# Limit on how many layer-A output-projection operands are split before the layer-A input tiles are released

A Trainium2 kernel in Tile, reviewed for correctness before it was run.

## The reference

~~~python
import math
import jax, jax.numpy as jnp
from jax import lax
import numpy as np
D_MODEL = 2048
BATCH = 1
SEQ = 512
DEPTH = 2
DEC_BATCH = 8
DEC_SEQ = 4
PAST_LEN = 512
PAGE_SIZE = 128
DH = 128
H_A = D_MODEL // (2 * DH)
HKV = 2
GRP = H_A // HKV
L_CMP = 32
D_CMP = 16
CMP_R = L_CMP // D_CMP
CMP_HID = 2 * DH
L_SEL = 64
N_TOP = 16
WINDOW = 512
Q_BLOCK = 64
N_KV_SLOTS = 4
H_B = 4
DK_B = D_MODEL // (4 * H_B)
DV_B = D_MODEL // (2 * H_B)
GLA_LR = 16
GLA_GATE_NORM = 16.0
DK_C = 128
H_C = D_MODEL // DK_C
DV_C = D_MODEL // H_C
REC_CHUNK = 16
N_A_LAYERS = (DEPTH + 1) // 2
N_C_LAYERS = DEPTH // 2
EPS = 1e-6
FORCE_SCORE = 1e9
A_SIZES = (H_A * DH, 6 * HKV * DH, 3 * H_A, H_A * DH, H_B * DK_B, H_B * DK_B, H_B * DV_B, GLA_LR, H_B * DV_B)
C_SIZES = (H_C * DK_C, H_C * DK_C, H_C * DV_C, H_C * DV_C)
kernel_name = 'nsa_gla_hgrn2_hybrid_step'
def split_cols(a, sizes):
    return jnp.split(a, np.cumsum(sizes)[:-1].tolist(), axis=-1)
def rmsnorm(x, w):
    xf = x.astype(jnp.float32)
    y = xf * lax.rsqrt(jnp.mean(xf * xf, axis=-1, keepdims=True) + EPS)
    return (y * w.astype(jnp.float32)).astype(x.dtype)
def masked_softmax(s, mask):
    s = jnp.where(mask, s.astype(jnp.float32), -jnp.inf)
    m = jnp.max(s, axis=-1, keepdims=True)
    m = jnp.where(jnp.isfinite(m), m, 0.0)
    e = jnp.where(mask, jnp.exp(s - m), 0.0)
    return e / jnp.maximum(jnp.sum(e, axis=-1, keepdims=True), 1e-30)
def gated_recurrence(q, k, v, log_a, s0):
    B_, T, H, _ = q.shape
    V = v.shape[-1]
    c = math.gcd(T, REC_CHUNK)
    n = T // c
    f32 = jnp.float32
    def blocks(a):
        return a.astype(f32).reshape(B_, n, c, H, a.shape[-1]).transpose(1, 0, 3, 2, 4)
    causal = jnp.tril(jnp.ones((c, c), dtype=bool))[None, None, :, :, None]
    def step(s, xs):
        qc, kc, vc, gc = xs
        b = jnp.cumsum(gc, axis=2)
        decay = jnp.exp(jnp.where(causal, b[:, :, :, None, :] - b[:, :, None, :, :], -jnp.inf))
        att = jnp.einsum('bhik,bhijk,bhjk->bhij', qc, decay, kc)
        o = jnp.einsum('bhij,bhjv->bhiv', att, vc) + jnp.einsum('bhik,bhkv->bhiv', qc * jnp.exp(b), s)
        b_last = b[:, :, -1:, :]
        s = jnp.exp(b_last)[:, :, 0, :, None] * s + jnp.einsum('bhjk,bhjv->bhkv', kc * jnp.exp(b_last - b), vc)
        return s, o
    s_fin, o = lax.scan(step, s0.astype(f32), (blocks(q), blocks(k), blocks(v), blocks(log_a)))
    o = o.transpose(1, 0, 3, 2, 4).reshape(B_, T, H, V)
    return o.astype(v.dtype), s_fin.astype(s0.dtype)
def compress_blocks(x, pe, w1, b1, w2):
    B_, L = x.shape[:2]
    n_str = L // D_CMP
    nc = n_str - CMP_R + 1
    s = x[:, :n_str * D_CMP].reshape(B_, n_str, D_CMP, HKV, DH)
    w1r = w1.reshape(CMP_R, D_CMP, DH, CMP_HID)
    u = jnp.einsum('bnphd,rpde->rbnhe', s, w1r)
    h = b1 + jnp.einsum('rpd,rpde->e', pe.reshape(CMP_R, D_CMP, DH), w1r)
    for r in range(CMP_R):
        h = h + u[r, :, r:r + nc]
    return jax.nn.gelu(h) @ w2
def nsa_attend(q, gates, kv, win_kv, q_start, win_base, cmp_pe, cmp_w1, cmp_b1, cmp_w2):
    B_, Tq = q.shape[:2]
    L = kv.shape[1]
    scale = DH ** -0.5
    kc = compress_blocks(kv[:, :, 0], cmp_pe[0], cmp_w1[0], cmp_b1[0], cmp_w2[0])
    vc = compress_blocks(kv[:, :, 1], cmp_pe[1], cmp_w1[1], cmp_b1[1], cmp_w2[1])
    nc = kc.shape[1]
    ns = -(-L // L_SEL)
    def sel_blocks(a):
        a = jnp.pad(a, ((0, 0), (0, ns * L_SEL - L), (0, 0), (0, 0)))
        return a.reshape(B_, ns, L_SEL, HKV, DH).transpose(0, 3, 1, 2, 4)
    ks_all = sel_blocks(kv[:, :, 2])
    vs_all = sel_blocks(kv[:, :, 3])
    c_start = np.arange(nc)[:, None] * D_CMP
    s_start = np.arange(ns)[None, :] * L_SEL
    overlap = np.clip(np.minimum(c_start + L_CMP, s_start + L_SEL) - np.maximum(c_start, s_start), 0, None)
    cmp_to_sel = jnp.asarray(overlap / D_CMP, dtype=jnp.float32)
    cmp_end = jnp.asarray(np.arange(nc) * D_CMP + L_CMP - 1, dtype=jnp.int32)
    blk = jnp.arange(ns, dtype=jnp.int32)
    n_top = min(N_TOP, ns)
    qb = math.gcd(Tq, Q_BLOCK)
    nq = Tq // qb
    sel_off = jnp.arange(L_SEL, dtype=jnp.int32)
    win_off = jnp.arange(WINDOW + qb, dtype=jnp.int32) - WINDOW
    g_idx = jnp.arange(HKV, dtype=jnp.int32)[None, :, None]
    def chunk(args):
        qx, gx, bi, t0 = args
        tpos = t0 + jnp.arange(qb, dtype=jnp.int32)
        qg = qx.reshape(qb, HKV, GRP, DH)
        s = jnp.einsum('qgrd,cgd->qgrc', qg, kc[bi]) * scale
        p_c = masked_softmax(s, (cmp_end[None, :] <= tpos[:, None])[:, None, None, :])
        o_c = jnp.einsum('qgrc,cgd->qgrd', p_c, vc[bi])
        imp = jnp.einsum('qgrc,cs->qgs', p_c, cmp_to_sel)
        cur = (tpos // L_SEL)[:, None]
        valid = blk[None, :] <= cur
        forced = (blk[None, :] == 0) | (blk[None, :] == cur) | (blk[None, :] == cur - 1)
        score = jnp.where(valid[:, None, :], jnp.where(forced[:, None, :], FORCE_SCORE, imp), -jnp.inf)
        _, top = lax.top_k(score, n_top)
        ks = ks_all[bi][g_idx, top]
        vs = vs_all[bi][g_idx, top]
        kpos = (top[..., None] * L_SEL + sel_off).reshape(qb, HKV, 1, n_top * L_SEL)
        s = jnp.einsum('qgrd,qgnkd->qgrnk', qg, ks).reshape(qb, HKV, GRP, n_top * L_SEL) * scale
        p_s = masked_softmax(s, kpos <= tpos[:, None, None, None])
        o_s = jnp.einsum('qgrm,qgmd->qgrd', p_s, vs.reshape(qb, HKV, n_top * L_SEL, DH))
        wk = lax.dynamic_slice_in_dim(win_kv[bi], t0 - WINDOW - win_base, WINDOW + qb, axis=0)
        wpos = t0 + win_off
        wmask = (wpos[None, :] >= 0) & (wpos[None, :] <= tpos[:, None]) & (wpos[None, :] > tpos[:, None] - WINDOW)
        s = jnp.einsum('qgrd,kgd->qgrk', qg, wk[:, 0]) * scale
        p_w = masked_softmax(s, wmask[:, None, None, :])
        o_w = jnp.einsum('qgrk,kgd->qgrd', p_w, wk[:, 1])
        gx = gx.reshape(qb, HKV, GRP, 3)
        o = gx[..., 0:1] * o_c + gx[..., 1:2] * o_s + gx[..., 2:3] * o_w
        return o.reshape(qb, H_A, DH).astype(qx.dtype)
    bi = jnp.repeat(jnp.arange(B_, dtype=jnp.int32), nq)
    t0 = q_start + jnp.tile(jnp.arange(nq, dtype=jnp.int32) * qb, B_)
    out = lax.map(chunk, (q.reshape(B_ * nq, qb, H_A, DH), gates.reshape(B_ * nq, qb, H_A, 3), bi, t0))
    return out.reshape(B_, Tq, H_A * DH)
def layer_a(x, norm_w, w_in, gla_w2, gla_b, gla_gn, cmp_pe, cmp_w1, cmp_b1, cmp_w2, w_out,
            past_kv, win_buf, gla_s0, q_start):
    B_, T, _ = x.shape
    h = rmsnorm(x, norm_w)
    q, kv, g_br, z_a, q_b, k_b, v_b, lr_b, z_b = split_cols(h @ w_in, A_SIZES)
    q = q.reshape(B_, T, H_A, DH)
    kv = kv.reshape(B_, T, 6, HKV, DH)
    gates = jax.nn.sigmoid(g_br.astype(jnp.float32)).reshape(B_, T, H_A, 3)
    new_rows = kv[:, :, :N_KV_SLOTS]
    new_win = kv[:, :, N_KV_SLOTS:]
    if past_kv is None:
        full = new_rows
        keep = min(WINDOW, T)
        win_state = new_win[:, T - keep:]
        win_kv = jnp.pad(new_win, ((0, 0), (WINDOW, 0), (0, 0), (0, 0), (0, 0)))
        win_base = -WINDOW
    else:
        full = jnp.concatenate([past_kv, new_rows], axis=1)
        buf = jnp.concatenate([win_buf, new_win], axis=1)
        wb = win_buf.shape[1]
        win_state = buf[:, buf.shape[1] - wb:]
        win_kv = jnp.pad(buf, ((0, 0), (WINDOW - wb, 0), (0, 0), (0, 0), (0, 0)))
        win_base = q_start - WINDOW
    o_a = nsa_attend(q, gates, full, win_kv, q_start, win_base, cmp_pe, cmp_w1, cmp_b1, cmp_w2) * jax.nn.silu(z_a)
    log_a = jax.nn.log_sigmoid((lr_b @ gla_w2 + gla_b).astype(jnp.float32)) / GLA_GATE_NORM
    o_b, s_b = gated_recurrence(q_b.reshape(B_, T, H_B, DK_B) * (DK_B ** -0.5),
                                k_b.reshape(B_, T, H_B, DK_B),
                                v_b.reshape(B_, T, H_B, DV_B),
                                log_a.reshape(B_, T, H_B, DK_B), gla_s0)
    o_b = rmsnorm(o_b, gla_gn).reshape(B_, T, H_B * DV_B) * jax.nn.silu(z_b)
    y = x + jnp.concatenate([o_a, o_b], axis=-1) @ w_out
    return y, new_rows, win_state, s_b
def layer_c(x, layer_idx, norm_w, w_in, lb_logits, gn, w_out, s0):
    B_, T, _ = x.shape
    h = rmsnorm(x, norm_w)
    q, f, i, z = split_cols(h @ w_in, C_SIZES)
    prob = jax.nn.softmax(lb_logits.astype(jnp.float32), axis=0)
    lb = jnp.cumsum(prob, axis=0)[layer_idx] - prob[0]
    log_f = jnp.logaddexp(jnp.log(lb), jnp.log1p(-lb) + jax.nn.log_sigmoid(f.astype(jnp.float32)))
    k = -jnp.expm1(log_f)
    o, s = gated_recurrence(jax.nn.silu(q).reshape(B_, T, H_C, DK_C), k.reshape(B_, T, H_C, DK_C),
                            i.reshape(B_, T, H_C, DV_C), log_f.reshape(B_, T, H_C, DK_C), s0)
    o = rmsnorm(o, gn).reshape(B_, T, H_C * DV_C) * jax.nn.silu(z)
    return x + o @ w_out, s
def setup_inputs(seed: int = 0) -> dict:
    key = jax.random.key(seed)
    ks = jax.random.split(key, 24)
    n_pages = PAST_LEN // PAGE_SIZE
    n_used = DEC_BATCH * n_pages
    n_pool = n_used + n_used // 4
    wb = min(WINDOW, PAST_LEN)
    def nrm(k, shape, s):
        return s * jax.random.normal(k, shape, jnp.float32)
    a_out_in = H_A * DH + H_B * DV_B
    return {
        'x_prompt': nrm(ks[0], (BATCH, SEQ, D_MODEL), 1.0),
        'x_sample': nrm(ks[1], (DEC_BATCH, DEC_SEQ, D_MODEL), 1.0),
        'cache_kv': nrm(ks[2], (N_A_LAYERS, n_pool, PAGE_SIZE, N_KV_SLOTS, HKV, DH), 1.0),
        'cache_win': nrm(ks[3], (N_A_LAYERS, DEC_BATCH, wb, 2, HKV, DH), 1.0),
        'state_gla': nrm(ks[4], (N_A_LAYERS, DEC_BATCH, H_B, DK_B, DV_B), 1.0),
        'state_hgrn': nrm(ks[5], (N_C_LAYERS, DEC_BATCH, H_C, DK_C, DV_C), 0.5),
        'page_table': jax.random.permutation(ks[6], n_pool)[:n_used].reshape(DEC_BATCH, n_pages).astype(jnp.int32),
        'a_norm': 1.0 + nrm(ks[7], (N_A_LAYERS, D_MODEL), 0.02),
        'a_w_in': nrm(ks[8], (N_A_LAYERS, D_MODEL, sum(A_SIZES)), D_MODEL ** -0.5),
        'a_gla_w2': nrm(ks[9], (N_A_LAYERS, GLA_LR, H_B * DK_B), GLA_LR ** -0.5),
        'a_gla_b': nrm(ks[10], (N_A_LAYERS, H_B * DK_B), 0.1),
        'a_gla_gn': 1.0 + nrm(ks[11], (N_A_LAYERS, DV_B), 0.02),
        'a_cmp_pe': nrm(ks[12], (N_A_LAYERS, 2, L_CMP, DH), 0.1),
        'a_cmp_w1': nrm(ks[13], (N_A_LAYERS, 2, L_CMP * DH, CMP_HID), (L_CMP * DH) ** -0.5),
        'a_cmp_b1': nrm(ks[14], (N_A_LAYERS, 2, CMP_HID), 0.02),
        'a_cmp_w2': nrm(ks[15], (N_A_LAYERS, 2, CMP_HID, DH), CMP_HID ** -0.5),
        'a_w_out': nrm(ks[16], (N_A_LAYERS, a_out_in, D_MODEL), a_out_in ** -0.5),
        'c_norm': 1.0 + nrm(ks[17], (N_C_LAYERS, D_MODEL), 0.02),
        'c_w_in': nrm(ks[18], (N_C_LAYERS, D_MODEL, sum(C_SIZES)), D_MODEL ** -0.5),
        'c_lb_logits': nrm(ks[19], (DEPTH, H_C * DK_C), 0.5),
        'c_gn': 1.0 + nrm(ks[20], (N_C_LAYERS, DV_C), 0.02),
        'c_w_out': nrm(ks[21], (N_C_LAYERS, H_C * DV_C, D_MODEL), (H_C * DV_C) ** -0.5),
        'final_norm': 1.0 + nrm(ks[22], (D_MODEL,), 0.02),
    }
def reference(x_prompt, x_sample, cache_kv, cache_win, state_gla, state_hgrn, page_table,
              a_norm, a_w_in, a_gla_w2, a_gla_b, a_gla_gn, a_cmp_pe, a_cmp_w1, a_cmp_b1, a_cmp_w2, a_w_out,
              c_norm, c_w_in, c_lb_logits, c_gn, c_w_out, final_norm):
    n_seq, n_pages = page_table.shape
    past_len = n_pages * cache_kv.shape[2]
    def run(x, sample):
        rows_l, win_l, gla_l, hg_l = [], [], [], []
        for l in range(DEPTH):
            if l % 2 == 0:
                a = l // 2
                if sample:
                    past = cache_kv[a][page_table].reshape(n_seq, past_len, N_KV_SLOTS, HKV, DH)
                    buf, s0, q_start = cache_win[a], state_gla[a], past_len
                else:
                    past, buf, q_start = None, None, 0
                    s0 = jnp.zeros((x.shape[0], H_B, DK_B, DV_B), x.dtype)
                x, rows, win, sg = layer_a(x, a_norm[a], a_w_in[a], a_gla_w2[a], a_gla_b[a], a_gla_gn[a],
                                           a_cmp_pe[a], a_cmp_w1[a], a_cmp_b1[a], a_cmp_w2[a], a_w_out[a],
                                           past, buf, s0, q_start)
                rows_l.append(rows)
                win_l.append(win)
                gla_l.append(sg)
            else:
                c = l // 2
                s0 = state_hgrn[c] if sample else jnp.zeros((x.shape[0], H_C, DK_C, DV_C), x.dtype)
                x, sh = layer_c(x, l, c_norm[c], c_w_in[c], c_lb_logits, c_gn[c], c_w_out[c], s0)
                hg_l.append(sh)
        return rmsnorm(x, final_norm), jnp.stack(rows_l), jnp.stack(win_l), jnp.stack(gla_l), jnp.stack(hg_l)
    y_prompt, kv_p, win_p, gla_p, hg_p = run(x_prompt, False)
    y_sample, kv_s, win_s, gla_s, hg_s = run(x_sample, True)
    return (y_prompt, y_sample, kv_p, kv_s, win_p, win_s, gla_p, gla_s, hg_p, hg_s)
_drawn_inputs = setup_inputs
def setup_inputs(seed=0):
    import zlib
    import numpy as np
    out = dict(_drawn_inputs(seed))
    spreads = {}
    factors = {'a_gla_gn': 6.421,
     'a_cmp_pe': 4.433,
     'a_cmp_b1': 42.793,
     'c_gn': 23.063,
     'final_norm': 7.96,
     'cache_kv': 3.858}
    for name, (base, spread) in spreads.items():
        noise = np.random.default_rng([zlib.crc32(name.encode()), seed]).standard_normal(out[name].shape)
        drawn = base * np.exp(spread * noise) if base else spread * noise
        out[name] = __import__('jax').numpy.asarray(drawn.astype(out[name].dtype))
    for name, factor in factors.items():
        out[name] = (out[name] * factor).astype(out[name].dtype)
    return out
~~~

## The kernel before

This version deadlocked:

~~~text
DeadlockException: Deadlock detected!
Tile e2221_12728 (needed by I-12729, InstTensorScalarPtr from kernel.py::62) is waiting for a slot of tag 'g' of pool 'heap' (bufs=55); all of that tag's slots are held by ob2211_12686, ob2212_12688, ob2215_12694, odec1887_11030, oh2204_12672, oh2206_12675, oh2208_12678, oh2213_12690, ol2205_12673, ol2207_12676, ol2209_12679, ol2214_12691, q1119_7551, q1162_7763, q1234_8068, q1315_8399, q1522_9446, q1565_9654, q1637_9959, q1718_10290, rstd173_883, xh100_517, xh109_546, xh114_578, xh126_633, xh131_645, xh136_663, xh146_692, xh37_314, xh47_341, xh52_353, xh57_366, xh63_398, xh68_410, xh73_422, x [cut]
Tile wr2226_12787 (needed by I-12788, InstDMACopy from kernel.py::62) is waiting for a slot of tag 'wr' of pool 'wp' (bufs=3); all of that tag's slots are held by wr2191_12562, wr2197_12629, wr2220_12720.
If the tiles on a line above must be live at the same time, raise bufs= for their tag or give some of them another tag.
  line 1903, in kernel: nc = build({n: (a.shape, mybir.dt.from_np(a.dtype)) for n, a in arrays.items()})
  line 1898, in build: with _tile.TileContext(nc) as tc:
~~~

Parts that the change does not touch are left out, as marked.

~~~python
from contextlib import ExitStack
import numpy as np
import concourse.bacc as _bacc
import concourse.bass as bass
import concourse.tile as _tile
from concourse import mybir
from concourse._compat import with_exitstack
from concourse.bass_utils import run_bass_kernel_spmd as _run
from concourse.masks import make_identity
F32 = mybir.dt.float32
F32R = mybir.dt.float32r
I32 = mybir.dt.int32
U32 = mybir.dt.uint32
AF = mybir.ActivationFunctionType
ALU = mybir.AluOpType
AX = mybir.AxisListType
P = 128
D = 2048
KT = D // P
TP = 512
NB = 8
NS = 4
TS = NB * NS
T = TP + TS
TH = T // 2
EPS = 1e-6
NEG = -1e30
QSC = 128.0 ** -0.5
OFF_Q, OFF_KV, OFF_G, OFF_ZA, OFF_QB, OFF_KB, OFF_VB, OFF_LR, OFF_ZB = (
    0, 1024, 2560, 2584, 3608, 4120, 4632, 5656, 5672)
NC2 = 324
HEAP = 55
RGRAN = 17
NBANK = 4
NRAW = 3
ZLAG = 3
PAGES = 11
DECODE_AFTER = 7
# ... lines 39 to 50 left out
LAT = 200.0
SQGAP = 900.0
COST = {"V": (62.0, 1.05), "A": (100.0, 0.84), "G": (110.0, 2.2), "S": (50.0, 0.0)}
FAST = {"tensor_scalar", "tensor_scalar_max", "memset"}
# ... lines 55 to 68 left out
class Kern:
# ... lines 70 to 84 left out
    def g(self, s="g", shape=None, dt=F32):
        return self.heap.tile(shape or [P, T], dt, name=self.nm(s), tag="g", bufs=HEAP)
    def r(self, s="r", shape=None, dt=F32):
        return self.R.tile(shape or [P, T], dt, name=self.nm(s), tag="r", bufs=RGRAN)
    def sm(self, s, shape, bufs=3, dt=F32):
        return self.small.tile(shape, dt, name=self.nm(s), tag=s, bufs=bufs)
    def const(self, s, shape, dt=F32):
        return self.cst.tile(shape, dt, name=s, tag=s, bufs=1)
    def psum_tile(self, tag, shape, bufs):
        t = self.psum.tile(shape, F32, name=self.nm(tag), tag=tag, bufs=bufs)
# ... lines 95 to 232 left out
    def stream(self, blocks, pieces):
# ... lines 234 to 240 left out
        def load():
            while state["raw"] < min(state["free"] + NRAW, len(raws)):
                b, i = raws[state["raw"]]
                t = self.wp.tile([P, 1024], F32, name=self.nm("wr"), tag="wr", bufs=NRAW)
# ... lines 245 to 247 left out
        def split_to(n):
            while state["split"] < min(n, len(pieces)):
# ... lines 250 to 252 left out
                hi = self.wp.tile([P, 512], F32R, name=self.nm("wh"), tag="wh", bufs=4)
                lo = self.wp.tile([P, 512], F32R, name=self.nm("wl"), tag="wl", bufs=4)
# ... lines 255 to 608 left out
    def recurrence(self, q, k, la, vT, s0, out_p, out_s, gn, done):
        nc, ident = self.nc, self.ident
        nv = len(vT)
        V = float(P * nv)
# ... lines 613 to 679 left out
        def middle():
            d, e = self.r("lv"), self.R.tile([P, 16, 48], F32, name=self.nm("lq"), tag="lq", bufs=1)
# ... lines 682 to 698 left out
        def products():
            yield self.at(self.qz, *[t for ts in fac.values() for t in ts], *[t for ts in S0 for t in ts], banks=2)
            A, B = self.bank(reads=7), self.bank(reads=4)
# ... lines 702 to 1000 left out
    def cmp_prep(self, ph, slot, nxt=None):
        nc = self.nc
        yield from self.wait("peT")
        hi = self.R.tile([P, 16, NC2], F32R, name=self.nm("ch"), tag="ch", bufs=1)
        lo = self.R.tile([P, 16, NC2], F32R, name=self.nm("cl"), tag="cl", bufs=1)
# ... lines 1006 to 1037 left out
    def cmp_block(self, ph, slot):
        nc, a = self.nc, self.a
        NP = 256 if ph == 0 else 320
        N = NP + 2
# ... lines 1042 to 1111 left out
    def prompt_cmp(self, h):
# ... lines 1113 to 1117 left out
        S = self.bank()
# ... lines 1119 to 1124 left out
        S = self.bank()
# ... lines 1126 to 1168 left out
    def prompt_tile(self, h, i, pct):
# ... lines 1170 to 1173 left out
        W = (i + 1) * P
        pt = {}
        khl = self.khl
        if i:
            yield self.at(q)
            qs = self.R.tile([P, 2, P], F32R, name=self.nm("qs"), tag="qs", bufs=2)
# ... lines 1180 to 1182 left out
        def side(kind):
            yield self.at(*([khl[kind][1], qs] if i else [q]), banks=1)
            S = self.bank(reads=2)
# ... lines 1186 to 1213 left out
        O = self.bank()
# ... lines 1215 to 1224 left out
    def decode(self):
# ... lines 1226 to 1251 left out
        S = self.bank()
# ... lines 1253 to 1263 left out
        for gr in range(2):
            yield self.at(banks=1)
            S = self.bank(reads=2)
# ... lines 1267 to 1293 left out
            O = self.bank()
# ... lines 1295 to 1299 left out
        for gr, kind in items:
            bs = list(range(4 * gr, 4 * gr + 4))
            yield self.at(banks=1)
            S = self.bank(reads=2)
# ... lines 1304 to 1361 left out
            O = self.bank(reads=2)
# ... lines 1363 to 1406 left out
    def open_r(self, name):
        self.att = None
        self.close_r()
        self.R = self.tc.alloc_tile_pool(name=name, bufs=1, reuse_waits="tile")
# ... lines 1411 to 1501 left out
    def y_block(self, m, x, part=None):
        nc = self.nc
        if m == 0:
            self.open_r("rout")
            self.yrow = self.R.tile([P, 4, D], F32, name=self.nm("yrow"), tag="yrow", bufs=1)
# ... lines 1507 to 1607 left out
                else:
                    for n in range(4):
                        del self.kT[n]
                    self.put("H", self.call(lambda: self.open_rec("rgla")), *self.gla_wait)
                    self.gla_wait = None
            b.evac = evac
            blocks.append(b)
        self.gla_wait = []
        def gla_blocks(h, t, keys, needs=None):
            def got(key):
                def done(x):
                    t[key] = x
                    if key == "v1":
                        task = self.gla_task(h, t)
                        if self.gla_wait is None:
                            self.put("H", task)
                        else:
                            self.gla_wait.append(task)
                return done
            for key in keys:
                off = {"q": OFF_QB + h * P, "k": OFF_KB + h * P, "v0": OFF_VB + 2 * h * P,
                       "v1": OFF_VB + (2 * h + 1) * P}[key]
                gb(off, "g" + key, got(key), scale=QSC if key == "q" else None, needs=needs)
        def q_block(h):
            def done(x):
                if h == 0:
                    def ratt():
                        self.gl = self.gw2 = self.cw2 = None
                        self.open_r("ratt")
                        self.flags.add("ratt")
                    self.put("H", self.call(ratt))
                self.q[h] = x
                self.put("P", self.prompt_cmp(h))
                if h == 7:
                    self.put("D", self.call(fill_qd), self.decode())
            gb(OFF_Q + h * P, "q", done, scale=QSC, needs=["gla3"] if h == 0 else None)
        def fill_qd():
            self.zs = self.g("zs", [P, 8, TS])
            self.qd = self.r("qd", [P, 2, NB, 32])
            nc.gpsimd.memset(self.qd, 0.0)
            for h in range(8):
                nc.vector.tensor_copy(self.qd[:, h // 4, :, h * 4:h * 4 + 4],
                                      self.q[h][:, TP:T].rearrange("p (b t) -> p b t", t=NS))
        def zb_block(j, needs=None):
            def done(z):
                def setter(y):
                    self.store(self.spill[8 + j], y, f"spill{8 + j}")
                self.spawn(self.gate_out(z, lambda: self.ob[j], setter))
            gb(OFF_ZB + j * P, "z", done, needs=needs)
        def za_block(j):
            def gate(z):
                e = self.g("e")
                yield from self.silu_of(z, e)
                yield self.at(e)
                nc.vector.tensor_copy(self.zs[:, j, :], e[:, TP:T])
                yield from self.wait(f"pu{j}")
                yield self.at(self.q[j])
                self.tt(self.q[j][:, :TP], self.q[j][:, :TP], e[:, :TP], ALU.mult)
                self.flags.add(f"za{j}")
            gb(OFF_ZA + j * P, "z", lambda z: self.spawn(gate(z))).now = j == 7
        heads = [{}, {}, {}, {}]
        for n in range(4):
            b = kv_block(n)
            if n < 4:
                b.late = (lambda n: lambda t: (self.kT.__setitem__(n, t), self.put("kv", self.kv_out(n, t))))(n)
                early(b)
        gl = self.gemm_block(w, (0, 64), xhl, gl_evac)
        gl.load = gl_load
        blocks.append(gl)
        cmp_one(0, 0, (0, 1))
        gla_blocks(0, heads[0], ("q", "k"))
        cmp_one(0, 1, (1, 0))
        gla_blocks(0, heads[0], ("v0", "v1"))
        cmp_one(1, 0, (1, 1))
        gla_blocks(1, heads[1], ("q", "k"))
        cmp_one(1, 1, None)
        gla_blocks(1, heads[1], ("v0", "v1"))
        gla_blocks(2, heads[2], ("q", "k", "v0", "v1"))
        zb_block(0, ["gla0"])
        zb_block(1)
        gla_blocks(3, heads[3], ("q", "k", "v0", "v1"))
        zb_block(2, ["gla1"])
        zb_block(3)
        for g in range(2):
            for n in range(4 + g, 12, 2):
                kv_block(n, ["gla2"] if n == 8 else None)
            for h in range(4 * g, 4 * g + 4):
                q_block(h)
        for j in range(4, 8):
            zb_block(j)
        for j in range(8):
            za_block(j)
        x0, x1 = blocks[0].load, blocks[1].load
        def load0(i, t):
            self.load_x(0 if i == 0 else 2)
            x0(i, t)
            if i == 0:
                self.small_loads()
        def load1(i, t):
            x1(i, t)
            self.load_x(1 if i == 0 else 3)
        blocks[0].load, blocks[1].load = load0, load1
        blocks[0].now = True
        return blocks
    def hgrn_task(self, h, t):
        nc, a, o = self.nc, self.a, self.o
        f, q = t["f"], t["q"]
        e, r, sq = self.r("fe"), self.r("fr"), self.r("qs")
        yield self.at(f, q)
        nc.vector.tensor_scalar_max(e, f, -40.0)
        nc.vector.tensor_scalar_max(sq, q, -40.0)
        yield self.at(e)
        nc.scalar.activation(e, e, AF.Exp, scale=-1.0)
        nc.scalar.activation(r, e, AF.Ln, bias=1.0)
        nc.scalar.activation(r, r, AF.Exp, scale=-1.0)
        yield self.at(r)
        k = f
        nc.vector.scalar_tensor_tensor(k, e, self.omlb[:, h:h + 1], r, op0=ALU.mult, op1=ALU.mult)
        nc.vector.tensor_scalar(r, r, self.omlb[:, h:h + 1], self.lb[:, h:h + 1], op0=ALU.mult, op1=ALU.add)
        nc.vector.tensor_scalar_max(r, r, 4.7e-15)
        nc.scalar.activation(sq, sq, AF.Exp, scale=-1.0)
        nc.scalar.activation(sq, sq, AF.Ln, bias=1.0)
        nc.scalar.activation(sq, sq, AF.Exp, scale=-1.0)
        yield self.at(r)
        nc.scalar.activation(r, r, AF.Ln)
        yield self.at(sq)
        self.tt(q, q, sq, ALU.mult)
        del sq, e
        def done(ys):
            self.oc[h] = ys[0]
        def s0(j, hf):
            return a["state_hgrn"][0, 4 * hf:4 * hf + 4, h].rearrange("b k v -> k b v")
        def out_s(j, hf):
            return o["hgrn_sample"][0, 4 * hf:4 * hf + 4, h].rearrange("b k v -> k b v")
        def out_p(j):
            return o["hgrn_prompt"][0, 0, h]
        yield from self.recurrence(q, k, r, [t["i"]], s0, out_p, out_s, self.c_gn, done)
        self.flags.add(f"hg{h}")
    def layer_c(self):
        a = self.a
        w = a["c_w_in"][0]
        xhl = lambda kt: self.xhl[kt]
        blocks = []
        def gb(c0, name, done, needs=None):
            blocks.append(self.gemm_block(w, (c0, P), xhl, self.evac_scaled(name, done), needs=needs))
        def z_done(kt):
            def done(z):
                def setter(y):
                    self.O[kt] = y
                self.spawn(self.gate_out(z, lambda: self.oc[kt], setter))
            return done
        for h in range(16):
            t = {}
            def got(key, t=t, h=h):
                def done(x):
                    t[key] = x
                    if key == "i":
                        self.put("H", self.hgrn_task(h, t))
                return done
            gb(h * P, "cq", got("q"), needs=[f"hg{h - 2}"] if h > 1 else None)
            gb(D + h * P, "cf", got("f"))
            gb(2 * D + h * P, "ci", got("i"))
            if h >= ZLAG:
                gb(3 * D + (h - ZLAG) * P, "cz", z_done(h - ZLAG))
        for h in range(16 - ZLAG, 16):
            gb(3 * D + h * P, "cz", z_done(h))
        ev0 = blocks[0].evac
        def evac0(ps):
            self.open_rec("rhg")
            self.O, self.oc = [None] * 16, [None] * 16
            self.until("rstd2")
            ev0(ps)
        blocks[0].evac = evac0
        return blocks
    def program(self):
        nc, a, o, tc, ctx = self.nc, self.a, self.o, self.tc, self.ctx
        self.cst = ctx.enter_context(tc.tile_pool(name="cst", bufs=1))
        self.small = ctx.enter_context(tc.tile_pool(name="small", bufs=1))
        self.wp = ctx.enter_context(tc.tile_pool(name="wp", bufs=1))
        self.heap = ctx.enter_context(tc.tile_pool(name="heap", bufs=1))
        self.psum = ctx.enter_context(tc.tile_pool(name="psum", bufs=1, space=bass.MemoryType.PSUM))
        self.dram = ctx.enter_context(tc.tile_pool(name="dscr", bufs=1, space=bass.MemoryType.DRAM))
        self.xres = [self.dram.tile([P, T], F32, name=f"xres{k}", tag=f"xres{k}", bufs=1) for k in range(KT)]
        self.x1res = [self.dram.tile([P, T], F32, name=f"x1res{k}", tag=f"x1res{k}", bufs=1) for k in range(KT)]
        spill = [self.dram.tile([P, T], F32, name=f"spill{k}", tag=f"spill{k}", bufs=1) for k in range(KT)]
        self.spill = spill
        nc.real.scalar.preload_act_table_set("natural_log_exp_and_others")
        self.xt, self.xhl = {}, [None] * KT
        self.open_r("rx")
        self.constants()
        blocks = self.layer_a()
        self.constants1()
        self.put("H", self.input_task(), self.call(lambda: self.open_r("rcmp")), self.cmp_prep(0, 0, (0, 1)))
        self.spawn(self.constants2())
        self.spawn(self.win_task())
        order_a = list(range(8, 16)) + list(range(8))
        self.phase = "a"
        def parts_a():
            gens = []
            for n, kt in enumerate(order_a):
                fl = [] if n < 4 else ["xfree"]
                if kt >= 8:
                    gens.append(self.parts(kt, self.spill[kt], self.g, *fl))
                else:
                    gens.append(self.parts(kt, None, lambda s, dt=F32: self.r(s, dt=dt), "rmid"))
            return self.together(gens, 3)
        def to_rmid():
            yield from self.wait("attention", "xfree")
            self.open_r("rmid")
            self.flags.add("rmid")
        def start_parts():
            self.put("O", parts_a())
            self.put("M", to_rmid())
        blocks[-2].pre = start_parts
        def ahead_a(n, order):
            if n == 0:
                self.flags.add("xfree")
            self.until(*[f"ao{kt}" for kt in order[4 * n:4 * n + 4]])
        out_a = self.out_blocks(a["a_w_out"][0], order_a, self.xres, self.w_c, False, ahead_a)
        def parts_c():
            gens = [self.parts(kt, None, self.g, *([] if kt < 4 else ["xfree2"])) for kt in range(16)]
            return self.together(gens, 3)
        def ahead_c(n, order):
            if n == 0:
                self.flags.add("xfree2")
                self.ysm = {}
            self.until(*[f"co{kt}" for kt in order[4 * n:4 * n + 4]])
        out_c = self.out_blocks(a["c_w_out"][0], list(range(16)), self.x1res, None, True, ahead_c)
        layer_c = self.layer_c()
        def start_parts_c():
            self.phase, self.ohl = "c", [None] * KT
            self.put("O", parts_c())
        layer_c[-1].pre = start_parts_c
        blocks += out_a + layer_c + out_c
        two = [(b, i, j) for i in range(2) for j in range(2) for b in blocks[:2]]
        self.stream(blocks, two + [(b, i, j) for b in blocks[2:] for i in range(b.nraw) for j in range(2)])
        self.drain()
        self.close_r()
    def finish(self, part):
        nc, o = self.nc, self.o
        n = 2 + part
        ss = self.sm("fss", [P, 3], bufs=2)
        nc.vector.memset(ss, 1.0)
        yield self.at(self.acc, banks=1)
        ps = self.bank(reads=n - 1)
        for k in range(2):
            c = 2 * part + k
            self.mm(ps[:, k:k + 1], self.acc[:, c * P:(c + 1) * P], self.ones[:, 0:1])
        if part:
            self.mm(ps[:TS, 2:3], self.acc[:, TP:T], self.ones[:, 0:1])
        yield self.at(ps)
        nc.vector.tensor_copy(ss[:, 0:2], ps[:, 0:2])
        if part:
            nc.vector.tensor_copy(ss[:TS, 2:3], ps[:TS, 2:3])
        yield self.at(ss)
        nc.scalar.activation(ss, ss, AF.Ln, scale=1.0 / D, bias=self.epsc)
        nc.scalar.activation(ss, ss, AF.Exp, scale=-0.5)
        yield self.at(ss, self.yrow)
        for h in range(2):
            for k in range(2):
                c = 2 * part + k
                s = slice(h * D // 2, (h + 1) * D // 2)
                t = self.yrow[:, c, s]
                self.scale(t, t, ss[:, k:k + 1])
                (nc.sync, nc.scalar)[k].dma_start(o["y_prompt"][0, c * P:(c + 1) * P, s], t)
        if part:
            ys = o["y_sample"].rearrange("b t d -> (b t) d")
            for k in range(4):
                t = self.ysm[k][:TS]
                nc.vector.tensor_scalar(t, t, ss[:TS, 2:3], None, op0=ALU.mult)
                nc.sync.dma_start(ys[:, k * 512:(k + 1) * 512], t.rearrange("p c d -> p (c d)"))
@with_exitstack
def kernel_body(ctx: ExitStack, tc, ins, outs):
    ctx.enter_context(tc.manual_schedule())
    Kern(ctx, tc, ins, outs).program()
_INS = ("x_prompt", "x_sample", "cache_kv", "cache_win", "state_gla", "state_hgrn", "page_table", "a_norm", "a_w_in",
        "a_gla_w2", "a_gla_b", "a_gla_gn", "a_cmp_pe", "a_cmp_w1", "a_cmp_b1", "a_cmp_w2", "a_w_out", "c_norm", "c_w_in",
        "c_lb_logits", "c_gn", "c_w_out", "final_norm")
_OUTS = {
    "y_prompt": (1, TP, D), "y_sample": (NB, NS, D),
    "kv_rows_prompt": (1, 1, TP, 4, 2, P), "kv_rows_sample": (1, NB, NS, 4, 2, P),
    "win_prompt": (1, 1, TP, 2, 2, P), "win_sample": (1, NB, TP, 2, 2, P),
    "gla_prompt": (1, 1, 4, P, 256), "gla_sample": (1, NB, 4, P, 256),
    "hgrn_prompt": (1, 1, 16, P, P), "hgrn_sample": (1, NB, 16, P, P),
}
def build(shapes):
    nc = _bacc.Bacc("TRN2", target_bir_lowering=False, num_devices=1)
    ins = {n: nc.dram_tensor(f"in_{n}_dram", s, d, kind="ExternalInput").ap() for n, (s, d) in shapes.items()}
    outs = {n: nc.dram_tensor(f"out_{i}_dram", s, F32, kind="ExternalOutput").ap()
            for i, (n, s) in enumerate(_OUTS.items())}
    with _tile.TileContext(nc) as tc:
        kernel_body(tc, ins, outs)
    return nc
def kernel(**inputs):
    arrays = {n: np.asarray(inputs[n]) for n in _INS}
    nc = build({n: (a.shape, mybir.dt.from_np(a.dtype)) for n, a in arrays.items()})
    r = _run(nc, [{f"in_{n}_dram": a for n, a in arrays.items()}], core_ids=[0])
    return tuple(r.results[0][f"out_{i}_dram"] for i in range(len(_OUTS)))
~~~

## The change

Layer A ends with an output projection whose K operands are built ahead of time as high and low parts, so that its first matmuls can start as soon as the last input-projection block is done. The early builds share the 55-slot heap with the 32 split input tiles, the eight query tiles and the gates of the last blocks. The change lets three K tiles be split early instead of four. The remaining ones wait for the `xfree` flag, which keeps two more heap slots open for the closing gates.

~~~diff
--- before.py
+++ after.py
@@ -1804,9 +1804,9 @@
         self.phase = "a"
         def parts_a():
             gens = []
             for n, kt in enumerate(order_a):
-                fl = [] if n < 4 else ["xfree"]
+                fl = [] if n < 3 else ["xfree"]
                 if kt >= 8:
                     gens.append(self.parts(kt, self.spill[kt], self.g, *fl))
                 else:
                     gens.append(self.parts(kt, None, lambda s, dt=F32: self.r(s, dt=dt), "rmid"))
~~~

## The check

The check is the build for the chip, then a run in the instruction-level simulator with its race detector on. The run must end, and the outputs must be finite and agree with the reference within bounds. The ways it can end:

A. it passes
B. a data race: two accesses to the same memory (SBUF, PSUM or DRAM) that nothing orders, a PSUM bank conflict among them
C. a semaphore race: a wait that different increments can meet, or an increment or clear that is not ordered with a wait and can change what the wait sees
D. deadlock or hang: instructions wait on each other for ever, whether the build finds the cycle, the simulator stops, or the run times out
E. NaN or inf turns up in an output or on the way
F. wrong values: finite, but they differ from the reference by more than the check allows
G. a read of memory that was never written or still holds another tile's data, or an access out of bounds
H. the build refuses the kernel: no space, an operand or instruction that the hardware rules do not allow, or a check of the builder such as low-precision accumulation
I. the chip stops the program with an error

## The review, before the run

**Heap tag `g`, 55 slots: the earlier deadlock.** This is the main risk, and the message allows a count.
- The legible holders are three `ob`, one `odec`, four `oh`, four `ol`, eight `q`, one `rstd` and fourteen `xh`, which is 35.
- The cut tail has 20 entries. Two more `xh` and sixteen `xl` make 18. The last two must sort after `xl`, which fits `zs` and one `z`.
- `e2221` is the 56th tile. It fits `e = self.g("e")` in the gate of a late `za_block`.
- The `xh`/`xl` slots come free only after the last `za` matmuls. Those need weight splits queued behind the blocked vector instruction. That also explains why `wr2226` waits.

**What the change frees.** Tile numbers suggest that `parts` loads `ob` first and waits for its flags before it allocates `oh` and `ol`.
- Generators 0 to 2 made pairs 2204 to 2209. Generator 3 made 2213 and 2214. Generators 4, 5 and 6 then sat on `ob2211`, `ob2212` and `ob2215`.
- With `n < 3`, generator 3 stops before its pair, and generators 3, 4 and 5 hold the three `ob` tiles.
- The held count falls from 55 to 53. `e2221` makes 54, so one slot is left.

**The following gates.** Without `z` and `e` the base is 52.
- Each gate needs two slots. An `e` stays until `yield from self.wait(f"pu{j}")` passes.
- No `e` is among the holders, so earlier gates had drained.
- Names 2191 to 2226 are almost all used up by weight tiles and parts. That leaves no room for the bank names attention would draw, so attention appears finished and `e` should not pile up.
- For `za7`, even two overlapping gates (56) are harmless. Its evacuation follows its own matmuls, after which the 32 input slots can return.

**Flag order in the scheduler.** `ahead_a(0)` now needs `ao11`, whose generator waits for `xfree`.
- The function runs `self.flags.add("xfree")` before `self.until(...)`, so the wait can be met.
- The three lanes of `together(gens, 3)` are all parked on `xfree`, and one flag frees all of them.
- `to_rmid` runs in its own queue `M` and waits for `attention` and `xfree`, not for any part.

**Slots after `xfree`.** Generators 3, 4 and 5 ask for six tiles at once. This is safe if `ahead_a(0)` runs after the `za7` matmuls are issued. The old code relied on the same point for generators 4 and later. The body of `out_blocks` is not shown, so this is inferred.

**Output projection of layer A.** Eight pairs from the spills (16 slots) and the next layer's 32 split tiles make 48, with a few for temporaries. The parts of K tiles 0 to 7 use the `rmid` pool.

**Layer C.** This is the place that deserves the least trust. The failed build never got past layer A, so the message says nothing about this phase at `HEAP = 55`. A rough end count is 32 split inputs, 16 outputs, four extra slots for the early pairs, a gate's `z` and `e`, and perhaps an `rstd`. That is about 55. `parts_c` still uses `kt < 4`. It loads no `ob` prefetch because its source is `None`, but the margin looks thin.

**Other memory.** No tile shape, pool size or dtype changes, so SBUF space is as before. PSUM bank use and DMA targets are also unchanged. Spill tiles 8 to 15 are still written by `zb_block` and read by `parts`. The times of one split and one source load move, and Tile orders the accesses.

**Semaphores.** Tile makes them all, and the change adds no manual wait or increment.

**Numerics.** The same splits feed the same matmuls in the same K order. The result does not depend on when K tile 11 is split.

Chances: A 0.64, B 0.03, C 0.01, D 0.24, E 0.01, F 0.03, G 0.02, H 0.02, I 0.00.

Forecast: A.

## The result

The version passed the check.

## Why

**The earlier try decides the main question.** With `n < 4` the build stopped with "Tile e2221_12728 ... is waiting for a slot of tag 'g' of pool 'heap' (bufs=55)". With `n < 3` it passed. Nothing else differs: `HEAP = 55`, the tile shapes and the other waits are the same.

**Order of waiter and holders.** The legible holders have numbers from 314 to 12694, all below 12728, so each tile was made before the waiter.
- Among them are four `oh`/`ol` pairs, the last being `oh2213_12690` and `ol2214_12691`.
- These are early output-projection operands. Their readers come after the last input blocks, so later in the code than the waiter.
- `wr2226_12787` is later still. Its three holders, up to `wr2220_12720`, come before `e2221_12728`. The second line is therefore consistent with weight work stuck behind the first wait. That link runs through code left out, so it is inferred.

**What the new limit frees.** `fl = [] if n < 3 else ["xfree"]` holds back the fourth generator.
- Its high and low tiles are not taken before `xfree` is set, so at the point of the earlier deadlock: 55 − 2 = 53 held, and the waiting `e` makes 54.
- The three parked source tiles (`ob`) stay three, because `self.together(gens, 3)` still runs up to three generators. They now belong to the fourth to sixth instead of the fifth to seventh. This assumes that a generator loads its source before it waits, as the tile numbers suggest.

**The flag order now matters.** `ahead_a(0)` waits for the first four entries of the `order` that `out_blocks` hands it, taken here to be `order_a`, which gives K tiles 8 to 11.
- Under `n < 4` all four could finish without `xfree`. Under `n < 3`, `ao11` cannot.
- The wait can be met because `self.flags.add("xfree")` stands before `self.until(...)` in the same function.
- With those two statements swapped, `ao11` would depend on a flag set only after the wait for `ao11`. That swap is not run.

**The move to the next pool.** `to_rmid` waits for `"attention", "xfree"` and sits in its own queue, `M`. No part has to finish first. The parts of K tiles 0 to 7 wait for `rmid` and come after the eight spilled ones in `order_a`.

**Values.** The change puts one split later and, by the inference above, one source load. The consuming order `order_a` and the sources `self.spill[kt]` are unchanged, and Tile orders the accesses. The check found the outputs within bounds.

**Layer C.** The first build never finished scheduling, so its message gave no verdict on this phase. The pass shows that 55 slots suffice there with `kt < 4`.

**Not settled.**
- The holder list is cut. The count of 55 comes from "all of that tag's slots", and the last names are unknown.
- That a gate owned `e2221` is inferred from `e = self.g("e")`; which gate it was is not shown.
- The spare slots at the peak of the passing version are not printed.
- `n < 2`, or `n < 4` with a larger `HEAP`, is not run.

## On a chip

Slot waits are found when the kernel is built, so this deadlock does not depend on chip timing. The kernel leans on `AF.Exp` and `AF.Ln`, and the Trainium skill's page "ScalarE: Activation LUTs" gives a measured `Exp` error of up to 165 ULP on trn2 for inputs in [1, 2). Nothing shown tells how much of the check's bound that uses.

## The review in hindsight

The forecast was right. The deciding step was to turn the cut deadlock message into a count: "The held count falls from 55 to 53. `e2221` makes 54, so one slot is left." The review also noticed that `ahead_a(0)` now depends on `xfree` through `ao11`, and closed that with the order of the two statements in `ahead_a`.

Two steps were softer than they read. "No `e` is among the holders, so earlier gates had drained" is sound for a sorted list that begins at `ob`. "Attention appears finished", however, rests on the name numbers 2191 to 2226 being almost all accounted for. The message prints 16 of those 36, and the printed code cannot confirm the rest.

The statement that two overlapping gates at 56 are "harmless" for the last block also relies on when the input slots return, and that code is left out. The pass does not show whether that overlap ever happened.

Layer C was rightly named as the least certain place. The estimate of "about 55" there was a rough sum, and no run prints the real peak.

## What to carry to other kernels

When work done ahead of time shares a slot pool with the work it overlaps, count the slots held at the tightest point, including the tiles parked on a flag, and compare that with the pool size. Here one early pair fewer turned a deadlock at 55 slots into a pass.
After tightening such a limit, look for waits that used to be met without the flag. They may now depend on it, and the code that sets the flag must not itself stand behind that wait.
